# A change to a kernel

A Trainium2 kernel in raw Bass. Each change is traced through the code before it is run; then its result is given, and at the end why.

## The inputs

From the reference program:

~~~python
D_MODEL = 1024
BATCH = 1
SEQ = 256
DEPTH = 2
DEC_BATCH = 8
DEC_SEQ = 4
PAST_LEN = 2048
PAGE_SIZE = 128
D_A = 3 * D_MODEL // 8
A_HEADS = 4
A_HEAD_DIM = D_A // A_HEADS
CHUNK = 128
D_B = 3 * D_MODEL // 8
POOL_WINDOWS = (2, 4, 8, 16)
N_POOL_GROUPS = len(POOL_WINDOWS)
POOL_GD = D_B // N_POOL_GROUPS
MAX_WINDOW = max(POOL_WINDOWS)
POOL_BUF = MAX_WINDOW - 1
D_X = D_MODEL - D_A - D_B
X_HEADS = 4
X_HEAD_DIM = D_X // X_HEADS
N_MEM = 256
D_IN = 2 * D_A + D_B + D_X
D_FF = ((8 * D_MODEL // 3) + 255) // 256 * 256
N_EXPERTS = 8
TOP_K = 2
D_FF_E = 7 * D_MODEL // 2
N_DENSE = (DEPTH + 1) // 2
N_MOE = DEPTH // 2
EPS = 1e-6
kernel_name = "hybrid_gmlp_pool_memxattn_decode_step"
_drawn_inputs = setup_inputs
def setup_inputs(seed: int = 0) -> dict:
    key = jax.random.key(seed)
    ks = iter(jax.random.split(key, 32))
    f32 = jnp.float32
    def nrm(shape, scale):
        return jax.random.normal(next(ks), shape, f32) * scale
    def gain(shape):
        return 1.0 + 0.05 * jax.random.normal(next(ks), shape, f32)
    return {
        "x_prompt": nrm((BATCH, SEQ, D_MODEL), 1.0),
        "x_sample": nrm((DEC_BATCH, DEC_SEQ, D_MODEL), 1.0),
        "mem_prompt": nrm((BATCH, N_MEM, D_MODEL), 1.0),
        "state_pool": nrm((DEPTH, DEC_BATCH, POOL_BUF, D_B), 1.0),
        "cache_mem_k": nrm((DEPTH, DEC_BATCH, N_MEM, X_HEADS, X_HEAD_DIM), 1.0),
        "cache_mem_v": nrm((DEPTH, DEC_BATCH, N_MEM, X_HEADS, X_HEAD_DIM), 1.0),
        "g_mix_norm": gain((DEPTH, D_MODEL)),
        "w_in": nrm((DEPTH, D_MODEL, D_IN), D_MODEL ** -0.5),
        "g_v": gain((DEPTH, D_A)),
        "w_spatial": nrm((DEPTH, A_HEADS, CHUNK, CHUNK), 0.5 * CHUNK ** -0.5),
        "b_spatial": gain((DEPTH, A_HEADS, CHUNK)),
        "w_pool": nrm((DEPTH, N_POOL_GROUPS, POOL_GD, POOL_GD), POOL_GD ** -0.5),
        "s_pool": gain((DEPTH, D_B)),
        "g_mem": gain((DEPTH, D_MODEL)),
        "w_mem_kv": nrm((DEPTH, D_MODEL, 2 * D_X), D_MODEL ** -0.5),
        "g_group": gain((DEPTH, D_MODEL)),
        "w_out": nrm((DEPTH, D_MODEL, D_MODEL), D_MODEL ** -0.5),
        "g_ffn_norm": gain((DEPTH, D_MODEL)),
        "w_dense_gate": nrm((N_DENSE, D_MODEL, D_FF), D_MODEL ** -0.5),
        "w_dense_up": nrm((N_DENSE, D_MODEL, D_FF), D_MODEL ** -0.5),
        "w_dense_down": nrm((N_DENSE, D_FF, D_MODEL), D_FF ** -0.5),
        "w_router": nrm((N_MOE, D_MODEL, N_EXPERTS), D_MODEL ** -0.5),
        "w_moe_gate": nrm((N_MOE, N_EXPERTS, D_MODEL, D_FF_E), D_MODEL ** -0.5),
        "w_moe_up": nrm((N_MOE, N_EXPERTS, D_MODEL, D_FF_E), D_MODEL ** -0.5),
        "w_moe_down": nrm((N_MOE, N_EXPERTS, D_FF_E, D_MODEL), D_FF_E ** -0.5),
        "g_final": gain((D_MODEL,)),
    }
def setup_inputs(seed=0):
    import zlib
    import numpy as np
    out = dict(_drawn_inputs(seed))
    spreads = {}
    factors = {}
    for name, (base, spread) in spreads.items():
        noise = np.random.default_rng([zlib.crc32(name.encode()), seed]).standard_normal(out[name].shape)
        drawn = base * np.exp(spread * noise) if base else spread * noise
        out[name] = __import__('jax').numpy.asarray(drawn.astype(out[name].dtype))
    for name, factor in factors.items():
        out[name] = (out[name] * factor).astype(out[name].dtype)
    return out
~~~

## The kernel

This version passes the check below. Parts that the changes do not touch are left out, as marked.

~~~python
from contextlib import ExitStack
import concourse.bass as bass
import concourse.mybir as mybir
import numpy as np
D, SEQ, DEPTH, NREQ, REQT = 1024, 256, 2, 8, 4
DA = DB = 384
DX, HEADS, HD, NMEM = 256, 4, 64, 256
AH, AHD = 4, 96
WINDOWS, GD, PBUF = (2, 4, 8, 16), 96, 15
FF, NE, FFE = 2816, 8, 3584
EPS = 1e-6
P = 128
KD = D // P
NS = NREQ * REQT
NT = SEQ + NS
ROWS = (P, P, NS)
# ... lines 17 to 19 left out
MIX_CH = Q_CH + CK_CH + UV_CH + CV_CH + WO_CH
# ... lines 21 to 24 left out
C_UP = DEPTH * KV_CH + MIX_CH
C_DOWN = C_UP + UP_CH
C_MIX1 = C_DOWN + DOWN_CH
C_MOE = C_MIX1 + MIX_CH
C_LAYER = (DEPTH * KV_CH - KV_CH, C_MIX1 - KV_CH)
STEPS = FFE // 256
EXP_CH = 3 * STEPS
ROUND_CH = NE * EXP_CH
N_CH = C_MOE + ROUND_CH
# ... lines 34 to 39 stand in the diff
EVENTS = 8
E_MIX01, E_MIX2, E_V, E_A, E_B, E_O, E_FFN01, E_FFN2 = range(1, EVENTS + 1)
# ... lines 42 to 44 left out
def _columns():
    at, n = {}, 0
# ... lines 47 to 50 left out
        at[name] = (n, n + width)
# ... lines 52 to 58 left out
def build(nc, io):
    F, FR, I32 = mybir.dt.float32, mybir.dt.float32r, mybir.dt.int32
    ACT, ALU, AX = mybir.ActivationFunctionType, mybir.AluOpType, mybir.AxisListType
    ctx = ExitStack()
    with ctx:
        sb = lambda n, s, d=F: ctx.enter_context(nc.sbuf_tensor(n, s, d))
        sem = lambda n: ctx.enter_context(nc.semaphore(n))
# ... lines 66 to 73 left out
        ms = sb("ms", [P, NORMS, 3])
        rstd = sb("rstd", [P, NORMS, 3])
        half = sb("half", [P, 3])
        kv = sb("kv", [P, DEPTH, 2, 2 * DX])
# ... lines 78 to 83 stand in the diff
            ph = lambda n, s, d=F: room.enter_context(nc.sbuf_tensor(n, s, d))
            xn = ph("xn", [P, 3, D])
# ... lines 86 to 95 left out
            with phase() as first_half:
                ph = lambda n, s, d=F: first_half.enter_context(nc.sbuf_tensor(n, s, d))
                qs_hi = ph("qs_hi", [P, 2, NREQ * DIAG], FR)
                qs_lo = ph("qs_lo", [P, 2, NREQ * DIAG], FR)
            with phase() as second_half:
                ph = lambda n, s, d=F: second_half.enter_context(nc.sbuf_tensor(n, s, d))
# ... lines 102 to 112 left out
        with phase() as room:
            ph = lambda n, s, d=F: room.enter_context(nc.sbuf_tensor(n, s, d))
            HT_hi = ph("HT_hi", [P, NF, NT], FR)
            HT_lo = ph("HT_lo", [P, NF, NT], FR)
            sg = ph("sg", [P, 2, NT])
            hf = ph("hf", [P, 2, NT])
            yT = ph("yT", [P, 2, NT])
# ... lines 120 to 135 stand in the diff
            nfirst = ph("nfirst", [P, 3])
            left = ph("left", [P, 3, NE])
            mask = ph("mask", [P, 3, NE])
            expo = ph("expo", [P, 3, NE])
            gden = ph("gden", [P, 3])
            gate = ph("gate", [P, 3, NE])
            posm = ph("posm", [P, 3, NE])
# ... lines 143 to 148 stand in the diff
            return const[0:rows, a:b]
        ident = C("ident")
# ... lines 151 to 158 left out
        before, ones, slots = C("before"), C("ones"), C("slots")
        router = C("router").rearrange("p (k e) -> p k e", k=KD)
        at = 0
# ... lines 162 to 169 left out
        raw_full = [sem(f"raw_full{i}") for i in range(RAWS)]
        hi_ready, lo_ready, chunk_used = sem("hi_ready"), sem("lo_ready"), sem("chunk_used")
        mem_in = [sem(f"mem_in{t}") for t in range(2)]
        first_in, table_in = sem("first_in"), sem("table_in")
        const_in, state_in, x_in, gain_in = (sem(n) for n in ("const_in", "state_in", "x_in", "gain_in"))
        preset, masked, zeroed = sem("preset"), sem("masked"), sem("zeroed")
        squares, rstd_ok, rows_ok = sem("squares"), sem("rstd_ok"), sem("rows_ok")
        turned, turned_hi, turned_lo = sem("turned"), sem("turned_hi"), sem("turned_lo")
        act_chain, dve_chain, pool_chain = sem("act_chain"), sem("dve_chain"), sem("pool_chain")
        S = {n: sem(n) for n in (
            "kv_out", "q_out", "qs_out", "kT_done", "kT_out", "sc_done", "max_out", "exp_done", "smax_out",
            "sexp_done", "v_done", "vg_out", "v_out", "xb_done", "xb_out", "PT_done", "PT_out", "sPT_done",
            "sPT_out", "ug_out", "o_done", "os_rows_out", "os_done", "o_out", "dT_done", "dT_out", "mix_done", "a_out",
            "y_done", "b_out", "op_out", "tile_done", "x_mixed", "silu_out", "hf_out", "H_out", "yT_done", "yT_out",
# ... lines 184 to 190 stand in the diff
            c, row = c
            if not (isinstance(c, int) and c < RAWS):
                sp.wait_ge(lo_ready, c - RAWS + 1)
            sp.dma_start(raw[:, slot, :], io["stream"][bass.ds(row * P, P), :]).then_inc(raw_full[slot], 16)
        def split_hi(act, c, lap, slot):
            act.wait_ge(raw_full[slot], 16 * lap + 16)
            if not (isinstance(c, int) and c < SPL):
                act.wait_ge(chunk_used, c - SPL + 1)
            nc.scalar.activation(whi[:, slot % SPL, :], raw[:, slot, :], ACT.Copy).then_inc(hi_ready, 1)
# ... lines 200 to 226 left out
        def _(sp):
# ... lines 228 to 262 left out
            sp.wait_ge(S["rounds_ok"], 1)
            n_rounds = nc.sync.value_load(rounds[0:1, 0:1], min_val=1, max_val=MAX_ROUNDS)
# ... lines 265 to 271 left out
            for t in range(3):
                out = io["y_prompt"][t * P:(t + 1) * P, :] if t < 2 else io["y_sample"]
                sp.wait_ge(S["fin_out"], t + 1)
                sp.dma_start(out, xm[0:ROWS[t], t, :]).then_inc(final_stored, 16)
# ... lines 276 to 278 left out
        def _(pool):
            n_chain = [0]
            def link(ins):
                n_chain[0] += 1
                ins.then_inc(pool_chain, 1)
# ... lines 284 to 289 stand in the diff
                sums = ss
                if second is not None:
                    link(nc.gpsimd.tensor_tensor(ms[:, n, a:b], ss[:, n, a:b], ss[:, second, a:b], ALU.add))
                    sums = ms
                link(nc.gpsimd.tensor_scalar(ms[:, n, a:b], sums[:, n, a:b], 1.0 / width, EPS, ALU.mult, ALU.add))
                nc.gpsimd.tensor_tensor(rstd[:, n, a:b], ms[:, n, a:b], half[:, a:b], ALU.pow).then_inc(rstd_ok, 1)
# ... lines 296 to 303 left out
            for l in range(DEPTH):
# ... lines 305 to 327 left out
                pool.wait_ge(chunk_used, C_LAYER[l] + 10)
# ... lines 329 to 334 left out
                power(event(l, E_FFN01), N_FFN, D, 0, 2, N_FFN2)
                power(event(l, E_FFN2), N_FFN, D, 2, 3, N_FFN2)
            pool.wait_ge(turned_lo, KD * TURNS)
            pool.wait_ge(stored, 16 * (MEM_STORES + LAYER_STORES * DEPTH))
# ... lines 339 to 344 stand in the diff
        def _(act):
            n_chain = [0]
            def link(ins):
                n_chain[0] += 1
                ins.then_inc(act_chain, 1)
                act.wait_ge(act_chain, n_chain[0])
            def sum_squares(src, n, tiles=(0, 1, 2), signal=True):
# ... lines 352 to 356 left out
                if signal:
                    act.sem_inc(squares, 1)
# ... lines 359 to 390 left out
            for l in range(DEPTH):
# ... lines 392 to 421 left out
                act.wait_ge(chunk_used, c0 + 10)
# ... lines 423 to 435 left out
                act.wait_ge(chunk_used, c0 + 12)
# ... lines 437 to 441 left out
                nc.scalar.activation(ob[0:NS, 2, :], bank[7][0:NS, 0:DX], ACT.Copy).then_inc(S["o_out"], 1)
# ... lines 443 to 455 left out
                for t in range(3):
                    act.wait_ge(S["x_mixed"], 6 * l + 4 + t)
# ... lines 458 to 463 stand in the diff
                            at = C_UP + 2 + j
                            split_hi(act, c, i + at // RAWS, at % RAWS)
                            act.wait_ge(chunk_used, C_UP + RAWS * i + j + 1)
                            nc.scalar.activation(sg[:, j % 2, :], bank[2 + 2 * (j % 2)][:, 0:NT], ACT.Silu)\
                                .then_inc(S["silu_out"], 1)
                    for f in range(NF // RAWS * RAWS, NF):
                        hi_static(act, C_UP + 2 + f)
                        act.wait_ge(chunk_used, C_UP + f + 1)
                        nc.scalar.activation(sg[:, f % 2, :], bank[2 + 2 * (f % 2)][:, 0:NT], ACT.Silu)\
                            .then_inc(S["silu_out"], 1)
                    act.sem_inc(S["yT_out"], 2)
                    for i in range(DOWN_CH // RAWS):
                        for what in (2, 3, "y0", 4, "y1", 5, 6, "y2", 7, "y3"):
# ... lines 477 to 483 left out
                            if j % 2:
                                act.wait_ge(chunk_used, C_DOWN + RAWS * i + 3 * (j + 1) // 2)
# ... lines 486 to 494 left out
            act.wait_ge(S["rounds_ok"], 1)
            n_rounds = nc.scalar.value_load(rounds[0:1, 0:1], min_val=1, max_val=MAX_ROUNDS)
# ... lines 497 to 504 stand in the diff
                    act.wait_ge(S["gat_done"], 2 * q + b + 1)
                    nc.scalar.activation(gT_hi[:, j, 4 * b:4 * b + 4, :].rearrange("p a b -> p (a b)"), bank[b][:, :],
                                         ACT.Copy).then_inc(S["gat_hi"], 1)
                def silu_of(cb, s, extra=0):
                    act.wait_ge(chunk_used, cb + 3 * s - 1 + RAWS * extra)
                    nc.scalar.activation(esg[:, s % 2, :], bank[2 + s % 2][:, 0:256], ACT.Silu).then_inc(S["esilu"], 1)
                def turned_of(g0, s, extra=0):
# ... lines 512 to 518 stand in the diff
                def step(cb, lap, g0, s, extra=0):
                    silu_of(cb, s, extra)
                    hi(cb, lap, 3 * s + 2, extra)
                    turned_of(g0, s, extra)
# ... lines 523 to 529 stand in the diff
                    s = STEPS - 2
                    silu_of(cb, s)
                    hi(cb, lap, 3 * s + 2)
                    if last:
# ... lines 534 to 537 left out
                        act.wait_ge(chunk_used, cb + EXP_CH - 2)
# ... lines 539 to 543 left out
                    hi(cb, lap, 3 * s + 3)
                    hi(cb, lap, 3 * s + 4)
# ... lines 546 to 559 stand in the diff
                    gathered_hi(q, 0, b)
                hi(cb, lap, 1)
                act.wait_ge(chunk_used, cb)
                step(cb, lap, g0, 0)
                step(cb, lap, g0, 1)
                with nc.scalar.Fori(0, NE // 2 - 1) as pair:
                    for j in range(2):
                        expert(2 * pair + j, j, False)
# ... lines 568 to 574 stand in the diff
            V = nc.vector
            n_chain = [0]
            def link(ins):
                n_chain[0] += 1
                ins.then_inc(dve_chain, 1)
                dve.wait_ge(dve_chain, n_chain[0])
# ... lines 581 to 587 left out
            def turn_lo(l, which, n_tok, blocks=range(KD)):
                for k in blocks:
                    dve.wait_ge(turned_hi, KD * use(l, which) + k + 1)
                    V.scalar_tensor_tensor(out=hT_lo[:, k, 0:n_tok], in0=bank[k % 2][:, 0:n_tok],
                                           scalar=gains[:, l, which, k:k + 1], in1=hT_hi[:, k, 0:n_tok].bitcast(F),
                                           op0=ALU.mult, op1=ALU.subtract).then_inc(turned_lo, 1)
# ... lines 594 to 608 left out
            for l in range(DEPTH):
# ... lines 610 to 731 left out
                if l == 0:
                    dve.sem_inc(S["H_out"], 2)
                    def hidden(f, j):
                        dve.wait_ge(S["silu_out"], f + 1)
                        up_ps = bank[3 + 2 * (j % 2)][:, 0:NT]
                        at = bass.ds(f * NT, NT)
                        V.tensor_tensor(HT_hi[:, :, :].rearrange("p a b -> p (a b)")[:, at], sg[:, j % 2, :], up_ps, ALU.mult)
                        V.tensor_tensor(hf[:, j % 2, :], sg[:, j % 2, :], up_ps, ALU.mult).then_inc(S["hf_out"], 1)
# ... lines 740 to 750 left out
                    dve.sem_inc(S["x_dense"], 2)
                    with V.Fori(0, DOWN_CH // RAWS) as i:
                        for what in (2, 3, 4, "x0", 5, 6, "x1", 7, "x2", "x3"):
                            if isinstance(what, int):
                                at = C_DOWN + what
                                split_lo(dve, at + RAWS * i, at % RAWS)
                            else:
                                j = int(what[1])
                                dve.wait_ge(S["y_turned"], 4 * i + j + 1)
                                for t0, t1, r in ((0, 2, P), (2, 3, NS)):
                                    at = x[0:r, t0:t1, bass.ds((4 * i + j) * P, P)]
                                    last = V.tensor_tensor(at, at, bank[j % 2][0:r, t0 * P:t1 * P]
                                                           .rearrange("p (t d) -> p t d", d=P), ALU.add)
# ... lines 764 to 769 stand in the diff
            def gather_rows(t):
                r = ROWS[t]
                V.scalar_tensor_tensor(out=xm[0:r, t, :], in0=x[0:r, t, :], scalar=rstd[0:r, N_FFN, t:t + 1],
# ... lines 773 to 778 stand in the diff
            link(last)
            for t in range(3):
                last = V.max(top[0:ROWS[t], t, :], logits[0:ROWS[t], t, :])
            link(last)
# ... lines 783 to 814 left out
            for t in range(3):
                r = ROWS[t]
                last = V.tensor_scalar(posm[0:r, t, :], mask[0:r, t, :], FAR, -FAR, ALU.mult, ALU.add)
            link(last)
            dve.wait_ge(S["pos_done"], 1)
            for t in range(3):
# ... lines 821 to 826 stand in the diff
            V.tensor_tensor(rounds[:, :], over[:, 0:1], over[:, 1:2], ALU.add).then_inc(S["rounds_ok"], 1)
            dve.sem_inc(S["x_added"], 2)
            dve.wait_ge(S["rounds_ok"], 1)
            gather_rows(2)
            n_rounds = V.value_load(rounds[0:1, 0:1], min_val=1, max_val=MAX_ROUNDS)
# ... lines 832 to 854 stand in the diff
                        .then_inc(S["eh_out"], 1)
                def turned_of(g0, s, extra=0):
                    dve.wait_ge(S["eT_hi_out"], g0 + s + 1 + 2 * extra)
# ... lines 858 to 876 stand in the diff
                    lo(cb, 3 * s + 2, extra)
                    turned_of(g0, s, extra)
# ... lines 879 to 890 stand in the diff
                    if last:
                        turned_of(g0, s)
# ... lines 893 to 900 stand in the diff
                    gathered_lo(q + 1, 1 - j, 1)
                    lo(cb, 3 * s + 3)
                    lo(cb, 3 * s + 4)
                    s = STEPS - 1
                    hidden_of(g0, s)
# ... lines 906 to 936 stand in the diff
                with V.Fori(0, NE // 2 - 1) as pair:
# ... lines 938 to 941 left out
                V.tensor_scalar(posm[:, :, :], posm[:, :, :], -float(P), None, ALU.add).then_inc(S["pos_moved"], 1)
                dve.wait_ge(S["pos_moved"], r + 1)
            dve.wait_ge(gain_in, 32)
            for t in range(3):
                rr = ROWS[t]
                dve.wait_ge(rstd_ok, event(DEPTH, 1 + t))
                V.scalar_tensor_tensor(out=xm[0:rr, t, :], in0=x[0:rr, t, :], scalar=rstd[0:rr, N_MEM, t:t + 1],
                                       in1=g_rows[0:rr, :], op0=ALU.mult, op1=ALU.mult).then_inc(S["fin_out"], 1)
        @block.tensor
        def _(pe):
            T = nc.tensor
# ... lines 953 to 994 left out
            for l in range(DEPTH):
# ... lines 996 to 1039 left out
                for k in (5, 6, 7):
                    ms_ = rows_times(c0 + 6, 3 * (k - 5), 3, k, 0, False, k == 7)
# ... lines 1042 to 1239 left out
            pe.wait_ge(S["rounds_ok"], 1)
            pe.wait_ge(S["xm_out"], 2)
            pe.wait_ge(S["xm_tile1_out"], 1)
            n_rounds = T.value_load(rounds[0:1, 0:1], min_val=1, max_val=MAX_ROUNDS)
# ... lines 1244 to 1259 stand in the diff
                    last.then_inc(S["selT_done"], 1)
                def gate_up(cb, off, s, half_, j, extra=0):
# ... lines 1262 to 1266 left out
                    m.then_inc(chunk_used, 1)
# ... lines 1268 to 1272 left out
                def down(cb, g0, off, s, extra=0):
                    pe.wait_ge(lo_ready, cb + off + 1 + RAWS * extra)
                    pe.wait_ge(S["eT_out"], g0 + s + 1 + 2 * extra)
                    for b in range(2):
                        for n in range(2):
                            m = mm3(bank[6 + n][:, :], eT_hi[:, s % 2, b, :], eT_lo[:, s % 2, b, :],
# ... lines 1279 to 1292 stand in the diff
                    turn_hidden(g0, s, extra)
# ... lines 1294 to 1300 stand in the diff
                    s = STEPS - 2
                    if last:
# ... lines 1303 to 1349 stand in the diff
                step(cb, g0, 1, 0)
                with T.Fori(0, NE // 2 - 1) as pair:
# ... lines 1352 to 1398 left out
    put("slots", np.tile(np.arange(P, dtype=np.float32), (P, 1)))
    put("router", v["w_router"][0].reshape(KD, P, NE).transpose(1, 0, 2))
    return table
def _layer_tables(v):
    small = np.zeros((NS, DEPTH, AH, NS), np.float32)
    for b in range(NREQ):
        at = slice(b * REQT, (b + 1) * REQT)
        small[at, :, :, at] = v["w_spatial"][:, :, :REQT, :REQT].transpose(3, 0, 1, 2)
    out = np.zeros((DEPTH, P, N_LAYER), np.float32)
    at = 0
# ... lines 1409 to 1490 left out
~~~

## The check

Each version is built for the chip and then run in the instruction-level simulator with its race detector on. The run must end, and the outputs must be finite and agree with the reference within bounds. A version can fail by a data race, a semaphore race, a deadlock, NaN or inf, wrong values, a read of memory that it has not written, or a refusal by the build. The simulator fills memory that was never written with NaN and refuses most reads of bytes that still belong to an earlier tile.

## Change 1, to the kernel above

~~~diff
--- before.py
+++ after.py
@@ -34,6 +34,8 @@
 DIAG = P + HEADS * REQT
 MAX_ROUNDS = -(-NT // P)
 FAR = 8192.0
+SLOTS = MAX_ROUNDS * P
+Y_ROWS = (NE - 1) * SLOTS
 NEVER = -3.0e38
 NORMS = 8
 N_MEM, N_MIX, N_V, N_A, N_B, N_O, N_FFN, N_FFN2 = range(NORMS)
@@ -78,6 +80,9 @@
         rt_hi = sb("rt_hi", [P, KD, NE], FR)
         rt_lo = sb("rt_lo", [P, KD, NE], FR)
         junk = sb("junk", [P, D], mybir.dt.bfloat16)
+        zero = sb("zero", [P, 256])
+        x_slots = nc.dram_tensor("x_slots", [NE * SLOTS, D], F, kind="Internal").ap()
+        y_slots = nc.dram_tensor("y_slots", [Y_ROWS + P, D], F, kind="Internal").ap()
         def phase():
             return ExitStack()
         with phase() as room:
@@ -120,16 +125,15 @@
         with phase() as room:
             ph = lambda n, s, d=F: room.enter_context(nc.sbuf_tensor(n, s, d))
             xm = ph("xm", [P, 3, D])
+            rows_e = ph("rows_e", [P, D])
             gT_hi = ph("gT_hi", [P, 2, KD, P], FR)
             gT_lo = ph("gT_lo", [P, 2, KD, P], FR)
             sel = ph("sel", [P, 3, P])
-            selT = ph("selT", [P, 2, NT], FR)
+            selT = ph("selT", [P, NT], FR)
             esg = ph("esg", [P, 2, 256])
             eh = ph("eh", [P, 2, 256])
             eT_hi = ph("eT_hi", [P, 2, 2, P], FR)
             eT_lo = ph("eT_lo", [P, 2, 2, P], FR)
-            y_hi = ph("y_hi", [P, D], FR)
-            y_lo = ph("y_lo", [P, D], FR)
             logitsT = ph("logitsT", [NE, NT])
             logits = ph("logits", [P, 3, NE])
             top = ph("top", [P, 3, 8])
@@ -143,6 +147,28 @@
             cmax = ph("cmax", [1, 1])
             over = ph("over", [1, 2])
             rounds = ph("rounds", [1, 1], I32)
+            base = ph("base", [P, NE])
+            key = ph("key", [P, 3, NE])
+            best = ph("best", [P, 3, 8])
+            tick = ph("tick", [P, 3])
+            pick = ph("pick", [P, 2, 3, NE])
+            weigh = ph("weigh", [P, 2, 3, NE])
+            place = ph("place", [P, 2, 3, NE])
+            at_pos = ph("at_pos", [P, 2, 3])
+            at_gate = ph("at_gate", [P, 2, 3])
+            at_row = ph("at_row", [P, 2, 3])
+            kept = ph("kept", [P, 2, 3])
+            in_round = ph("in_round", [P, 2, 3])
+            to_row = ph("to_row", [P, 2, 3], I32)
+            from_row = ph("from_row", [P, 2, 3], I32)
+            with phase() as last_half:
+                ph = lambda n, s, d=F: last_half.enter_context(nc.sbuf_tensor(n, s, d))
+                got = ph("got", [P, 3, D])
+            with phase() as last_half:
+                ph = lambda n, s, d=F: last_half.enter_context(nc.sbuf_tensor(n, s, d))
+                y_rows = ph("y_rows", [P, D])
+                y_hi = ph("y_hi", [P, D], FR)
+                y_lo = ph("y_lo", [P, D], FR)
         bank = [ctx.enter_context(nc.psum_tensor(f"bank{i}", [P, 512], F)) for i in range(8)]
         def C(name, rows=P):
             a, b = COL[name]
@@ -184,7 +210,10 @@
             "y_turned", "x_dense", "rt_out", "xm_out", "xm_tile1_out", "logit_done", "logitT_out", "logit_turned",
             "logit_out", "exp2_out", "pos_in", "pos_done", "rounds_ok", "pos_moved", "sel_out",
             "selT_done", "selT_out", "gat_done", "gat_hi", "gat_lo", "esilu", "eh_out", "eT_done", "eT_hi_out", "eT_out",
-            "y_hi_out", "y_out", "scat_done", "x_added", "fin_out")}
+            "y_hi_out", "y_out", "y_last_out", "scat_done", "x_added", "fin_out",
+            "to_row_out", "from_row_out", "got_added", "zero_set")}
+        zero_filled, x_spread, rows_in, y_saved, got_in = (
+            sem(n) for n in ("zero_filled", "x_spread", "rows_in", "y_saved", "got_in"))
         stored, final_stored = sem("stored"), sem("final_stored")
         block = ctx.enter_context(nc.Block())
         def load_chunk(sp, c, slot):
@@ -284,6 +313,7 @@
                 pool.wait_ge(pool_chain, n_chain[0])
             nc.gpsimd.memset(ss[:, :, :], 1.0)
             nc.gpsimd.memset(half[:, :], -0.5).then_inc(preset, 1)
+            nc.gpsimd.memset(zero[:, :], 0.0).then_inc(S["zero_set"], 1)
             pool.wait_ge(preset, 1)
             def power(done, n, width, a=0, b=3, second=None):
                 pool.wait_ge(squares, done)
@@ -339,6 +369,32 @@
             pool.wait_ge(gain_in, 16)
             link(nc.gpsimd.tensor_scalar(xm[:, 1, :], x[:, 1, :], rstd[:, N_FFN, 1:2], None, ALU.mult))
             nc.gpsimd.tensor_tensor(xm[:, 1, :], xm[:, 1, :], g_rows, ALU.mult).then_inc(S["xm_tile1_out"], 1)
+            pool.wait_ge(zero_filled, 32)
+            pool.wait_ge(S["xm_out"], 2)
+            pool.wait_ge(S["xm_tile1_out"], 1)
+            pool.wait_ge(S["to_row_out"], 1)
+            for j in range(2):
+                for t in range(3):
+                    r = ROWS[t]
+                    nc.gpsimd.indirect_dma_start(
+                        out=x_slots, out_offset=bass.IndirectOffsetOnAxis(ap=to_row[0:r, j, t:t + 1], axis=0),
+                        in_=xm[0:r, t, :], in_offset=None).then_inc(x_spread, 16)
+            pool.wait_ge(S["rounds_ok"], 1)
+            n_rounds = nc.gpsimd.value_load(rounds[0:1, 0:1], min_val=1, max_val=MAX_ROUNDS)
+            with nc.gpsimd.Fori(0, n_rounds) as r:
+                for j in range(2):
+                    if j == 0:
+                        pool.wait_ge(S["from_row_out"], r + 1)
+                        pool.wait_ge(y_saved, r * (16 * (NE - 1)) + 16 * NE)
+                    else:
+                        pool.wait_ge(S["got_added"], r * 6 + 3)
+                    nc.gpsimd.tensor_tensor(tick[:, :], half[:, :], half[:, :], ALU.mult)
+                    for t in range(3):
+                        rr = ROWS[t]
+                        nc.gpsimd.indirect_dma_start(
+                            out=got[0:rr, t, :], out_offset=None, in_=y_slots,
+                            in_offset=bass.IndirectOffsetOnAxis(ap=from_row[0:rr, j, t:t + 1], axis=0))\
+                            .then_inc(got_in, 16)
             for t in range(3):
                 power(event(DEPTH, 1 + t), N_MEM, D, t, t + 1)
         @block.scalar
@@ -458,6 +514,13 @@
                     sum_squares(x[:, :, 512:D], N_FFN2, (t,), signal=t > 0)
                 turn_hi(l, G_FFN, NT)
                 if l == 0:
+                    act.wait_ge(S["zero_set"], 1)
+                    blank = zero.rearrange("p (a d) -> p a d", a=1)
+                    nc.scalar.dma_start(x_slots.rearrange("(p a) (b d) -> p (a b) d", p=P, b=4),
+                                        blank.to_broadcast([P, NE * SLOTS // P * 4, D // 4])).then_inc(zero_filled, 16)
+                    nc.scalar.dma_start(y_slots[Y_ROWS:Y_ROWS + P, :].rearrange("p (b d) -> p b d", b=4),
+                                        blank.to_broadcast([P, 4, D // 4])).then_inc(zero_filled, 16)
+                    act.sem_inc(y_saved, 16)
                     with nc.scalar.Fori(0, NF // RAWS) as i:
                         for j in range(RAWS):
                             c = C_UP + 2 + RAWS * i + j
@@ -497,8 +560,10 @@
             with nc.scalar.Fori(0, n_rounds) as r:
                 def regs(e):
                     q = nc.scalar.snap(r * NE + e)
-                    return (q, nc.scalar.snap(q * EXP_CH + (C_MOE + 2)),
+                    return (q, nc.scalar.snap(r * (NE - 1) + e), nc.scalar.snap(q * EXP_CH + (C_MOE + 2)),
                             nc.scalar.snap(q * (EXP_CH // RAWS) + C_MOE // RAWS), nc.scalar.snap(q * STEPS))
+                def slot_rows(e):
+                    return bass.ds(nc.scalar.snap(r * P + e * SLOTS), P)
                 def hi(cb, lap, off, extra=0):
                     split_hi(act, cb + off + RAWS * extra, lap + (off + 2) // RAWS + extra, (off + 2) % RAWS)
                 def gathered_hi(q, j, b):
@@ -512,7 +577,15 @@
                     act.wait_ge(S["eT_done"], g0 + s + 1 + 2 * extra)
                     nc.scalar.activation(eT_hi[:, s % 2, :, :].rearrange("p a b -> p (a b)"), bank[4 + s % 2][:, 0:256],
                                          ACT.Copy).then_inc(S["eT_hi_out"], 1)
+                def y_left_of(w, cb):
+                    act.wait_ge(chunk_used, cb + EXP_CH)
+                    act.wait_ge(y_saved, w * 16 + 16)
+                    nc.scalar.activation(y_rows[:, 0:512], bank[6][:, :], ACT.Copy).then_inc(S["y_out"], 1)
+                def save_y(e, w):
+                    act.wait_ge(S["y_out"], w * 2 + 2)
+                    nc.scalar.dma_start(y_slots[slot_rows(e), :], y_rows[:, :]).then_inc(y_saved, 16)
                 def y_hi_of():
+                    act.wait_ge(S["got_added"], r * 6 + 6)
                     for n in range(2):
                         nc.scalar.activation(y_hi[:, n * 512:(n + 1) * 512], bank[6 + n][:, :], ACT.Copy)\
                             .then_inc(S["y_hi_out"], 1)
@@ -523,7 +596,10 @@
                     hi(cb, lap, 3 * s + 3, extra)
                     hi(cb, lap, 3 * s + 4, extra)
                 def expert(e, j, last):
-                    q, cb, lap, g0 = regs(e)
+                    q, w, cb, lap, g0 = regs(e)
+                    if not last:
+                        act.wait_ge(x_spread, 16 * 6)
+                        nc.scalar.dma_start(rows_e[:, :], x_slots[slot_rows(e + 1), :]).then_inc(rows_in, 16)
                     with nc.scalar.Fori(0, STEPS // 2 - 2) as p:
                         step(cb, lap, g0, 2, p)
                         step(cb, lap, g0, 3, p)
@@ -546,14 +622,14 @@
                     step(cb, lap, g0, s + 1)
                     s = STEPS
                     silu_of(cb, s)
-                    act.wait_ge(chunk_used, cb + EXP_CH)
-                    y_hi_of()
+                    y_left_of(w, cb)
                     hi(cb, lap, 3 * s + 2)
+                    save_y(e, w)
                     turned_of(g0, s)
                     hi(cb, lap, 3 * s + 3)
                     hi(cb, lap, 3 * s + 4)
                     step(cb, lap, g0, s + 1)
-                q, cb, lap, g0 = regs(0)
+                q, w, cb, lap, g0 = regs(0)
                 for off in (-2, -1, 0):
                     hi(cb, lap, off)
                 for b in range(2):
@@ -568,7 +644,7 @@
                 for j in range(2):
                     expert(NE - 2 + j, j, j == 1)
             for t in range(3):
-                act.wait_ge(S["x_added"], n_rounds * (6 * NE) + (2 if t == 2 else 0))
+                act.wait_ge(S["x_added"], n_rounds * 6 + (2 if t == 2 else 0))
                 sum_squares(x, N_MEM, (t,))
         @block.vector
         def _(dve):
@@ -764,6 +840,8 @@
                                 last.then_inc(S["x_dense"], 1)
             V.memset(logits[:, :, :], 0.0)
             V.memset(mask[:, :, :], 0.0)
+            V.memset(gate[:, :, :], 0.0)
+            V.tensor_scalar(base[:, :], slots[:, 0:NE], float(SLOTS), 1.0, ALU.mult, ALU.add)
             V.memset(posm[:, :, :], -FAR)
             dve.wait_ge(S["logit_done"], 1)
             V.tensor_copy(logitsT[:, :], bank[2][0:NE, 0:NT]).then_inc(S["logitT_out"], 1)
@@ -773,6 +851,7 @@
                                        in1=g_rows[0:r, :], op0=ALU.mult, op1=ALU.mult).then_inc(S["xm_out"], 1)
             dve.wait_ge(gain_in, 16)
             gather_rows(0)
+            V.memset(xm[:, 2, :], 0.0)
             dve.wait_ge(S["logit_turned"], 1)
             for t in range(3):
                 last = V.tensor_copy(logits[0:ROWS[t], t, :], bank[4][0:ROWS[t], t * NE:(t + 1) * NE])
@@ -821,6 +900,16 @@
                 r = ROWS[t]
                 last = V.tensor_tensor(posm[0:r, t, :], posm[0:r, t, :], bank[3][0:r, t * NE:(t + 1) * NE], ALU.add)
             link(last)
+            for t in range(3):
+                last = V.tensor_tensor(key[:, t, :], posm[:, t, :], base[:, :], ALU.add)
+            link(last)
+            link(V.tensor_tensor(key[:, :, :], key[:, :, :], mask[:, :, :], ALU.mult))
+            for t in range(3):
+                last = V.max(best[:, t, :], key[:, t, :])
+            link(last)
+            for j in range(2):
+                last = V.tensor_scalar(to_row[:, j, :], best[:, :, j], -1.0, None, ALU.add)
+            last.then_inc(S["to_row_out"], 1)
             link(V.reduce_max(cmax[:, :], bank[3][0:1, 3 * NE:4 * NE], AX.X))
             V.tensor_scalar(over[:, 0:1], cmax[:, :], float(P), 1.0, ALU.is_gt, ALU.add)
             link(V.tensor_scalar(over[:, 1:2], cmax[:, :], float(2 * P), None, ALU.is_gt))
@@ -832,23 +921,55 @@
             with V.Fori(0, n_rounds) as r:
                 def regs(e):
                     q = V.snap(r * NE + e)
-                    return q, V.snap(q * EXP_CH + (C_MOE + 2)), V.snap(q * STEPS)
+                    return q, V.snap(r * (NE - 1) + e), V.snap(q * EXP_CH + (C_MOE + 2)), V.snap(q * STEPS)
                 def lo(cb, off, extra=0):
                     split_lo(dve, cb + off + RAWS * extra, (off + 2) % RAWS)
                 def select(e):
                     for t in range(3):
-                        rr = ROWS[t]
-                        last = V.tensor_scalar(sel[0:rr, t, :], slots[0:rr, :], posm[0:rr, t, bass.ds(e, 1)], None,
-                                               ALU.is_equal)
+                        last = V.tensor_scalar(sel[:, t, :], slots[:, :], posm[:, t, e:e + 1], None, ALU.is_equal)
                     last.then_inc(S["sel_out"], 1)
+                def choices():
+                    for j in range(2):
+                        for t in range(3):
+                            last = V.tensor_scalar(pick[:, j, t, :], key[:, t, :], best[:, t, j:j + 1], None, ALU.is_equal)
+                    link(last)
+                    for j in range(2):
+                        V.tensor_tensor(weigh[:, j, :, :], pick[:, j, :, :], gate[:, :, :], ALU.mult)
+                        last = V.tensor_tensor(place[:, j, :, :], pick[:, j, :, :], posm[:, :, :], ALU.mult)
+                    link(last)
+                    V.reduce_sum(at_gate[:, :, :].rearrange("p j t -> p (j t)"),
+                                 weigh[:, :, :, :].rearrange("p j t e -> p (j t) e"), AX.X)
+                    last = V.reduce_sum(at_pos[:, :, :].rearrange("p j t -> p (j t)"),
+                                        place[:, :, :, :].rearrange("p j t e -> p (j t) e"), AX.X)
+                    link(last)
+                def rows_of_choices():
+                    V.tensor_scalar(in_round[:, :, :], at_pos[:, :, :], 0.0, None, ALU.is_ge)
+                    for j in range(2):
+                        last = V.tensor_scalar(kept[:, j, :], best[:, :, j], float(Y_ROWS), None, ALU.is_le)
+                    link(last)
+                    link(V.scalar_tensor_tensor(out=kept[:, :, :], in0=at_pos[:, :, :], scalar=float(P), in1=kept[:, :, :],
+                                                op0=ALU.is_lt, op1=ALU.mult))
+                    link(V.tensor_tensor(kept[:, :, :], kept[:, :, :], in_round[:, :, :], ALU.mult))
+                    for j in range(2):
+                        last = V.scalar_tensor_tensor(out=at_row[:, j, :], in0=best[:, :, j], scalar=-float(Y_ROWS + 1),
+                                                      in1=kept[:, j, :], op0=ALU.add, op1=ALU.mult)
+                    link(last)
+                    V.tensor_scalar(from_row[:, :, :], at_row[:, :, :], float(Y_ROWS), None, ALU.add)\
+                        .then_inc(S["from_row_out"], 1)
+                def add_got(j, t):
+                    rr = ROWS[t]
+                    if t == 0:
+                        dve.wait_ge(got_in, r * 96 + 48 * (j + 1))
+                    V.scalar_tensor_tensor(out=x[0:rr, t, :], in0=got[0:rr, t, :], scalar=at_gate[0:rr, j, t:t + 1],
+                                           in1=x[0:rr, t, :], op0=ALU.mult, op1=ALU.add).then_inc(S["got_added"], 1)
                 def gathered_lo(q, j, b):
                     dve.wait_ge(S["gat_hi"], 2 * q + b + 1)
                     V.tensor_tensor(gT_lo[:, j, 4 * b:4 * b + 4, :].rearrange("p a b -> p (a b)"), bank[b][:, :],
                                     gT_hi[:, j, 4 * b:4 * b + 4, :].rearrange("p a b -> p (a b)").bitcast(F), ALU.subtract)\
                         .then_inc(S["gat_lo"], 1)
-                def keep_selT(q, j):
-                    dve.wait_ge(S["selT_done"], q + 1)
-                    V.tensor_copy(selT[:, j, :], bank[0][:, 0:NT]).then_inc(S["selT_out"], 1)
+                def keep_selT():
+                    dve.wait_ge(S["selT_done"], r + 1)
+                    V.tensor_copy(selT[:, :], bank[0][:, 0:NT]).then_inc(S["selT_out"], 1)
                 def hidden_of(g0, s, extra=0):
                     dve.wait_ge(S["esilu"], g0 + s + 1 + 2 * extra)
                     V.tensor_tensor(eh[:, s % 2, :], esg[:, s % 2, :], bank[2 + s % 2][:, 256:512], ALU.mult)\
@@ -858,19 +979,23 @@
                     V.tensor_tensor(eT_lo[:, s % 2, :, :].rearrange("p a b -> p (a b)"), bank[4 + s % 2][:, 0:256],
                                     eT_hi[:, s % 2, :, :].rearrange("p a b -> p (a b)").bitcast(F), ALU.subtract)\
                         .then_inc(S["eT_out"], 1)
-                def y_lo_of(q):
+                def y_right_of(w, cb):
+                    dve.wait_ge(chunk_used, cb + EXP_CH)
+                    dve.wait_ge(y_saved, w * 16 + 16)
+                    V.tensor_copy(y_rows[:, 512:D], bank[7][:, :]).then_inc(S["y_out"], 1)
+                def y_lo_of():
                     for n in range(2):
-                        dve.wait_ge(S["y_hi_out"], 2 * q + n + 1)
+                        dve.wait_ge(S["y_hi_out"], r * 2 + n + 1)
                         last = V.tensor_tensor(y_lo[:, n * 512:(n + 1) * 512], bank[6 + n][:, :],
                                                y_hi[:, n * 512:(n + 1) * 512].bitcast(F), ALU.subtract)
-                    last.then_inc(S["y_out"], 1)
-                def add(q, e, *ms_):
+                    last.then_inc(S["y_last_out"], 1)
+                def add(e, *ms_):
                     for m in ms_:
                         t, n = m // 2, m % 2
                         rr = ROWS[t]
-                        dve.wait_ge(S["scat_done"], 6 * q + m + 1)
+                        dve.wait_ge(S["scat_done"], r * 6 + m + 1)
                         at = x[0:rr, t, n * 512:(n + 1) * 512]
-                        V.scalar_tensor_tensor(out=at, in0=bank[n][0:rr, :], scalar=gate[0:rr, t, bass.ds(e, 1)], in1=at,
+                        V.scalar_tensor_tensor(out=at, in0=bank[n][0:rr, :], scalar=gate[0:rr, t, e:e + 1], in1=at,
                                                op0=ALU.mult, op1=ALU.add).then_inc(S["x_added"], 1)
                 def step(cb, g0, s, extra=0):
                     hidden_of(g0, s, extra)
@@ -879,12 +1004,21 @@
                     lo(cb, 3 * s + 3, extra)
                     lo(cb, 3 * s + 4, extra)
                 def expert(e, j, last):
-                    q, cb, g0 = regs(e)
-                    if not last:
-                        select(e + 1)
-                    with V.Fori(0, STEPS // 2 - 2) as p:
-                        step(cb, g0, 2, p)
-                        step(cb, g0, 3, p)
+                    q, w, cb, g0 = regs(e)
+                    if last:
+                        for s in range(2, STEPS - 2):
+                            step(cb, g0, s)
+                            if s in (4, 5, 6):
+                                add_got(0, s - 4)
+                            if s in (9, 10, 11):
+                                add_got(1, s - 9)
+                    else:
+                        if isinstance(e, int):
+                            choices()
+                            select(e + 1)
+                        with V.Fori(0, STEPS // 2 - 2) as p:
+                            step(cb, g0, 2, p)
+                            step(cb, g0, 3, p)
                     s = STEPS - 2
                     hidden_of(g0, s)
                     lo(cb, 3 * s + 2)
@@ -893,8 +1027,9 @@
                         lo(cb, 3 * s + 3)
                         hidden_of(g0, s + 1)
                         turned_of(g0, s + 1)
-                        y_lo_of(q)
-                        add(q, e, 0, 1, 2, 3, 4, 5)
+                        y_lo_of()
+                        dve.wait_ge(S["got_added"], r * 6 + 6)
+                        add(e, 0, 1, 2, 3, 4, 5)
                         return
                     gathered_lo(q + 1, 1 - j, 0)
                     turned_of(g0, s)
@@ -906,31 +1041,29 @@
                     lo(cb, 3 * s + 2)
                     turned_of(g0, s)
                     lo(cb, 3 * s + 3)
-                    keep_selT(q + 1, 1 - j)
+                    if isinstance(e, int):
+                        keep_selT()
+                        rows_of_choices()
                     lo(cb, 3 * s + 4)
                     s = STEPS
                     hidden_of(g0, s)
-                    y_lo_of(q)
+                    y_right_of(w, cb)
                     lo(cb, 3 * s + 2)
                     turned_of(g0, s)
                     lo(cb, 3 * s + 3)
-                    add(q, e, 0, 1)
                     lo(cb, 3 * s + 4)
                     s = STEPS + 1
                     hidden_of(g0, s)
                     lo(cb, 3 * s + 2)
-                    add(q, e, 2, 3)
                     turned_of(g0, s)
                     lo(cb, 3 * s + 3)
-                    add(q, e, 4, 5)
                     lo(cb, 3 * s + 4)
                 select(0)
-                q, cb, g0 = regs(0)
+                q, w, cb, g0 = regs(0)
                 for off in (-2, -1, 0):
                     lo(cb, off)
                 for b in range(2):
                     gathered_lo(q, 0, b)
-                keep_selT(q, 0)
                 lo(cb, 1)
                 step(cb, g0, 0)
                 step(cb, g0, 1)
@@ -1244,16 +1377,18 @@
             with T.Fori(0, n_rounds) as r:
                 def regs(e):
                     q = T.snap(r * NE + e)
-                    return q, T.snap(q * EXP_CH + (C_MOE + 2)), T.snap(q * STEPS)
+                    return q, T.snap(r * (NE - 1) + e), T.snap(q * EXP_CH + (C_MOE + 2)), T.snap(q * STEPS)
                 def gather(b):
                     for k in range(4 * b, 4 * b + 4):
                         for t in range(3):
-                            rr = ROWS[t]
-                            last = T.matmul(bank[b][:, (k % 4) * P:(k % 4 + 1) * P], xm[0:rr, t, k * P:(k + 1) * P],
-                                            sel[0:rr, t, :], start=t == 0, stop=t == 2)
+                            last = T.matmul(bank[b][:, (k % 4) * P:(k % 4 + 1) * P], xm[:, t, k * P:(k + 1) * P],
+                                            sel[:, t, :], start=t == 0, stop=t == 2)
                     last.then_inc(S["gat_done"], 1)
-                def turn_sel(q):
-                    pe.wait_ge(S["gat_lo"], 2 * q + 2)
+                def turn_rows(b):
+                    for k in range(4 * b, 4 * b + 4):
+                        last = T.transpose(bank[b][:, (k % 4) * P:(k % 4 + 1) * P], rows_e[:, k * P:(k + 1) * P], ident)
+                    last.then_inc(S["gat_done"], 1)
+                def turn_sel():
                     for t in range(3):
                         rr = ROWS[t]
                         last = T.transpose(bank[0][:, t * P:t * P + rr], sel[0:rr, t, :], ident[0:rr, 0:rr])
@@ -1279,14 +1414,14 @@
                                     blk(whi, off + 2, 8 * b + 4 * n, 4), blk(wlo, off + 2, 8 * b + 4 * n, 4),
                                     s % STEPS == 0 and b == 0, s == STEPS - 1 and b == 1, skip_group_check=True)
                     m.then_inc(chunk_used, 1)
-                def scatter(q, j, *ms_):
+                def scatter(*ms_):
                     for m_ in ms_:
                         t, n = m_ // 2, m_ % 2
                         rr = ROWS[t]
-                        pe.wait_ge(S["x_added"], 6 * q + m_ + 1)
-                        T.matmul(bank[n][0:rr, :], selT[:, j, t * P:t * P + rr], y_hi[:, n * 512:(n + 1) * 512],
+                        pe.wait_ge(S["x_added"], r * 6 + m_ + 1)
+                        T.matmul(bank[n][0:rr, :], selT[:, t * P:t * P + rr], y_hi[:, n * 512:(n + 1) * 512],
                                  start=True, stop=False)
-                        T.matmul(bank[n][0:rr, :], selT[:, j, t * P:t * P + rr], y_lo[:, n * 512:(n + 1) * 512],
+                        T.matmul(bank[n][0:rr, :], selT[:, t * P:t * P + rr], y_lo[:, n * 512:(n + 1) * 512],
                                  start=False, stop=True).then_inc(S["scat_done"], 1)
                 def step(cb, g0, s, j, extra=0):
                     gate_up(cb, 3 * s, s + 1, 0, j, extra)
@@ -1294,7 +1429,7 @@
                     gate_up(cb, 3 * s + 1, s + 1, 1, j, extra)
                     down(cb, g0, 3 * s + 2, s, extra)
                 def expert(e, j, last):
-                    q, cb, g0 = regs(e)
+                    q, w, cb, g0 = regs(e)
                     with T.Fori(0, STEPS // 2 - 2) as p:
                         step(cb, g0, 2, j, p)
                         step(cb, g0, 3, j, p)
@@ -1303,47 +1438,42 @@
                         step(cb, g0, s, j)
                         turn_hidden(g0, s + 1)
                         down(cb, g0, 3 * s + 3, s + 1)
-                        pe.wait_ge(S["y_out"], q + 1)
-                        pe.wait_ge(S["selT_out"], q + 1)
-                        scatter(q, j, 0, 1, 2, 3, 4, 5)
+                        pe.wait_ge(S["y_last_out"], r + 1)
+                        pe.wait_ge(S["selT_out"], r + 1)
+                        scatter(0, 1, 2, 3, 4, 5)
                         return
-                    pe.wait_ge(S["sel_out"], q + 2)
-                    pe.wait_ge(S["selT_out"], q + 1)
-                    pe.wait_ge(S["x_added"], 6 * q + 2)
-                    gather(0)
+                    pe.wait_ge(rows_in, w * 16 + 16)
+                    turn_rows(0)
                     gate_up(cb, 3 * s, s + 1, 0, j)
                     turn_hidden(g0, s)
-                    gather(1)
+                    turn_rows(1)
                     gate_up(cb, 3 * s + 1, s + 1, 1, j)
                     down(cb, g0, 3 * s + 2, s)
                     s = STEPS - 1
                     pe.wait_ge(S["gat_lo"], 2 * q + 4)
                     gate_up(cb, 3 * s, s + 1, 0, 1 - j)
                     turn_hidden(g0, s)
-                    turn_sel(q + 1)
+                    if isinstance(e, int):
+                        pe.wait_ge(S["sel_out"], r * 2 + 2)
+                        turn_sel()
                     gate_up(cb, 3 * s + 1, s + 1, 1, 1 - j)
                     down(cb, g0, 3 * s + 2, s)
                     s = STEPS
                     gate_up(cb, 3 * s, s + 1, 0, 1 - j)
                     turn_hidden(g0, s)
                     gate_up(cb, 3 * s + 1, s + 1, 1, 1 - j)
-                    pe.wait_ge(S["y_out"], q + 1)
-                    pe.wait_ge(S["selT_out"], q + 2)
-                    scatter(q, j, 0, 1)
+                    pe.wait_ge(S["y_out"], w * 2 + 2)
                     down(cb, g0, 3 * s + 2, s)
                     s = STEPS + 1
                     gate_up(cb, 3 * s, s + 1, 0, 1 - j)
-                    scatter(q, j, 2, 3)
                     turn_hidden(g0, s)
                     gate_up(cb, 3 * s + 1, s + 1, 1, 1 - j)
-                    scatter(q, j, 4, 5)
                     down(cb, g0, 3 * s + 2, s)
-                q, cb, g0 = regs(0)
-                pe.wait_ge(S["sel_out"], q + 1)
-                pe.wait_ge(S["x_added"], 6 * q + 2)
+                q, w, cb, g0 = regs(0)
+                pe.wait_ge(S["sel_out"], r * 2 + 1)
+                pe.wait_ge(S["x_added"], r * 6 + 2)
                 gather(0)
                 gather(1)
-                turn_sel(q)
                 gate_up(cb, -2, 0, 0, 0)
                 gate_up(cb, -1, 0, 1, 0)
                 step(cb, g0, 0, 0)
~~~

### Trace

1. The diff, hunk by hunk.
- Constants `SLOTS` = 3·128 = 384 and `Y_ROWS` = 7·384 = 2688.
- New `zero` tile; DRAM `x_slots` [3072, 1024] and `y_slots` [2816, 1024].
- MoE room: `rows_e`, a single `selT`, routing tiles; `got` overlays `y_rows`/`y_hi`/`y_lo`.
- New semaphores `y_last_out`, `to_row_out`, `from_row_out`, `got_added`, `zero_set`, `zero_filled`, `x_spread`, `rows_in`, `y_saved`, `got_in`.
- Pool: zero memset, six indirect scatters, a round loop of indirect gathers.
- ACT: zero fills, `rows_e` loads, `y_left_of`, `save_y`, a changed `y_hi_of`, final `x_added` count n·6.
- DVE: memsets, `key`/`best`/`to_row`, `choices`, `rows_of_choices`, `add_got`, `y_right_of`; scatter adds only in the last expert.
- PE: `turn_rows` replaces `gather` except in the prologue, `turn_sel` moves to expert 6, `scatter` only in expert 7; `turn_sel` loses its `gat_lo` wait.

2. Routing arithmetic. `base` = 384e+1, `key` = (pos+384e+1)·mask, so a chosen expert gives at least 1 and any other gives 0. `best[...,0:2]` are the two chosen ones, and `to_row` = best−1 = 384e+pos. In `slot_rows(e)`, round 1, expert 3 begins at 128+1152 = 1280, which holds positions 128..255 of expert 3. This agrees. Expert 7 has best ≥ 2689, so `is_le` 2688 drops it to the blank row 2688, and `scatter` serves it. For rows 32..127 of tile 2 the mask is 0 and `at_pos` is a negative sum, so they also go to the blank row. The values hold.

3. Who writes the widened `xm[:, 2, :]` and `sel[:, t, :]`? `V.memset(xm[:, 2, :], 0.0)` precedes `gather_rows(2)`, with links between them, and PE waits `xm_out` 2. `posm` is preset to −FAR on all partitions, so `sel` is 0 there. No NaN enters through that door.

4. Is `y_saved` sound? It starts at 16 by `act.sem_inc(y_saved, 16)`. Save w waits `y_out` 2w+2, and the producers wait 16w+16. Round 0 ends at 16+112 = 128, and Pool waits 0+16·8 = 128. Round 1 ends at 240 and Pool waits 112+128 = 240. Only one save is in flight at a time. The Trainium skill's DMA page asks for a semaphore that is 0 at its first DMA use; this one is not, a risk that remains but with exact counts. `y_out` gets one increment each from ACT and DVE per w, and neither can run ahead of save w, so 2w+2 needs both.

5. Does `got` collide with its overlay? Pool's gather needs the last save of the round (`y_rows` free) and `from_row_out` r+1. DVE reaches that increment in round 1 only after `add` waited on all six `scat_done` of round 0, so the `y_hi`/`y_lo` reads are over. In the other direction ACT waits `got_added` 6r+6 before `y_hi_of`. The second gather batch waits `got_added` 6r+3, and the `got_in` waits of 96r+48 and 96r+96 count whole batches. That overlay closes.

6. `rows_e`: load w+1 is issued in expert e, and PE waits `rows_in` 16w+16. The former contents were read by `turn_rows` of the preceding expert; ACT already waited `gat_done` for those in `gathered_hi`. The source rows exist after `x_spread` 96, which follows `zero_filled` 32. The six scatters name distinct rows, two per token. Closed on the real indices.

7. Which experts are Python ints? The `Fori` runs pair = 0..2, so e = 0..5 are expressions; 6 and 7 are ints. So `select(7)`, `choices`, `turn_sel` and `keep_selT` run once a round, in expert 6. `sel_out` is 2r+1 at the prologue and 2r+2 in expert 6, `selT_done` is r+1. `gat_done` gets 2+7·2 = 16 a round, matching 2q+b+1 with q = 8r+e.

8. Now the removed block in the PE prologue. Before the change the order was `gather(0)`, `gather(1)`, `turn_sel(q)`, `gate_up(cb, -2, 0, 0, 0)`. `turn_sel` began with `pe.wait_ge(S["gat_lo"], 2 * q + 2)`. That wait protected bank 0 against the readers in `gathered_hi`/`gathered_lo`, and at the same time made PE hold until `gT_hi[:, 0]` and `gT_lo[:, 0]` were complete. Is it replaced? The new prologue is `pe.wait_ge(S["sel_out"], r * 2 + 1)`, `pe.wait_ge(S["x_added"], r * 6 + 2)`, `gather(0)`, `gather(1)`, `gate_up(cb, -2, 0, 0, 0)`. No `gat_lo` wait stands there. The other one, `pe.wait_ge(S["gat_lo"], 2 * q + 4)`, is in `expert`, after 13 steps have already used the operand.

9. Could a wait inside `gate_up` save it? Five of its lines are left out. Its arguments are `cb, off, s, half_, j, extra`; the gathered operand's count 2q+2 is not passed, and the caller for later experts places the `gat_lo` wait outside. A chunk wait on `lo_ready` does not help: DVE issues `for off in (-2, -1, 0): lo(cb, off)` first and only then `gathered_lo(q, 0, b)`. So `lo_ready` for offset −2 can be met while no byte of `gT_lo[:, 0]` has been written. `hi_ready` likewise comes from ACT's `hi(cb, lap, off)` loop ahead of `gathered_hi(q, 0, b)`.

10. By numbers, r = 0, q = 0: PE finishes `gather(1)` and raises `gat_done` to 2. ACT must then copy bank 1 to `gT_hi[:, 0, 4:8]` (`gat_hi` 2), and DVE must subtract into `gT_lo[:, 0, 4:8]` (`gat_lo` 2). PE meanwhile goes straight into the gate matmuls for chunks −2 and −1 with j = 0, which read `gT_hi[:, 0]` and `gT_lo[:, 0]`; those for −1 read these slices. The write and the read are on different engines with no semaphore path between them. The next trip where DVE's order forces completion is chunk offset 1, since `lo(cb, 1)` follows `gathered_lo`; `gate_up` of −2 and −1 come before it. In round 1 the same slots hold expert 6's rows (j alternates, so 6 used slot 0), which would be silently multiplied instead.

11. Bank 0 afterwards: the first `turn_rows(0)` comes in expert 0 at s = 12, after chunks whose `lo_ready` follows `gathered_lo`, so that reuse is ordered. The exposure is the gathered operand alone.

12. Remaining places: `zero.rearrange` and `to_broadcast` are builder helpers, with nothing printed against them. The MoE room sums to about 56 KB against 57,600 bytes for the `HT` room, so space growth is small. No cycle appears: the saves that expert 7's `got_added` needs are all issued earlier, in experts 0 to 6.

13. Weighing: the dropped `gat_lo` wait leaves PE reading `gT_hi`/`gT_lo` while ACT and DVE write them, in every round and on every schedule without an ordering edge. Stale or unwritten bytes and wrong values would only be its consequences. The non-zero start of `y_saved` and the indirect scatters rank below. The forecast is a data race at the first `gate_up` of the round loop.

Verdict before the run: it fails with a data race (chance of passing: 6 in 100).

### Result

The version read memory that it had not written, or went out of bounds.

~~~text
RuntimeError: Attempt to read data for sbuf tensor gT_lo (id: 48) accessed memory that's potentially conflicting with
  - table (line 89, 
~~~

## Trying a fix

Steps 8 to 10 found this fault: the message, cut off after `table (line 89,`, refuses a read of `gT_lo` (id 48) whose bytes still belong to the earlier tile `table`. The repair supplies the lost `gat_lo` wait at `2 * q + 2` before the first `gate_up`.

~~~diff
--- before.py
+++ after.py
@@ -1475,4 +1475,5 @@
                 gather(0)
                 gather(1)
+                pe.wait_ge(S["gat_lo"], 2 * q + 2)
                 gate_up(cb, -2, 0, 0, 0)
                 gate_up(cb, -1, 0, 1, 0)
~~~

DVE raises `gat_lo` only after `gat_hi`, so the wait covers both halves of both operands in slot 0. With q = 8r the count is 16r + 2, and its producers need only `gather(0)` and `gather(1)`, both already issued, so no cycle arises. Later increments follow PE's own `turn_rows`. The remaining risk is a second fault in the unexercised DRAM path: overlapping indirect scatters, or the nonzero start of `y_saved`. A pass is likelier than not. Chance of passing: 80 in 100.

The patched version failed with a data race.

~~~text
RaceCondition: Single-core race (core 0)
WRITE(tick) without proper synchronization with prior op WRITE(tick) which is Pool instruction #93, but this WRITE is only synchronized with Pool instructions through #86.
Prior Instruction I-610 :  PL TensorTensor wait:S[y_saved]>=R[Pool_tmp_607] out=[dt.float32@tick_set:[[3, 128], [1, 3]]] in=[dt.float32@half_set:[[3, 128], [1, 3]], dt.float32@half_set:[[3, 128], [1, 3]]] op=AluOpType.mult 
Current Instruction I-625 :  PL TensorTensor wait:S[got_added]>=R[Pool_tmp_622] out=[dt.float32@tick_set:[[3, 128], [1, 3]]] in=[dt.float32@half_set:[[3, 128], [1, 3]], dt.float32@half_set:[[3, 128], [1, 3]]] op=AluOpType.mult 
~~~

### A second try, on top of the first

The first fault is gone: no `gT_lo` read is refused, and a race it hid now shows. Instruction I-610 writes `tick` as Pool instruction #93 under the `y_saved` wait. I-625 writes `tick` again under the `got_added` wait, with Pool synchronised only through #86. The `tensor_tensor` that change 1 added raises nothing, and the gathers behind `got_added` prove no Pool completion. A repair can give each `tick` write an increment and make the next write wait for it. Waiting before the write keeps the gathers' own waits unchanged. The same slip stands in DVE: `choices` and `rows_of_choices` call `link` seven times inside the round loop, but `n_chain[0]` is a build-time count, so those waits hold nothing back from round 1 on.

~~~diff
--- before.py
+++ after.py
@@ -212,5 +212,5 @@
             "selT_done", "selT_out", "gat_done", "gat_hi", "gat_lo", "esilu", "eh_out", "eT_done", "eT_hi_out", "eT_out",
             "y_hi_out", "y_out", "y_last_out", "scat_done", "x_added", "fin_out",
-            "to_row_out", "from_row_out", "got_added", "zero_set")}
+            "to_row_out", "from_row_out", "got_added", "zero_set", "ticked")}
         zero_filled, x_spread, rows_in, y_saved, got_in = (
             sem(n) for n in ("zero_filled", "x_spread", "rows_in", "y_saved", "got_in"))
@@ -389,5 +389,6 @@
                     else:
                         pool.wait_ge(S["got_added"], r * 6 + 3)
-                    nc.gpsimd.tensor_tensor(tick[:, :], half[:, :], half[:, :], ALU.mult)
+                    pool.wait_ge(S["ticked"], r * 2 + j)
+                    nc.gpsimd.tensor_tensor(tick[:, :], half[:, :], half[:, :], ALU.mult).then_inc(S["ticked"], 1)
                     for t in range(3):
                         rr = ROWS[t]
@@ -923,4 +924,8 @@
                     q = V.snap(r * NE + e)
                     return q, V.snap(r * (NE - 1) + e), V.snap(q * EXP_CH + (C_MOE + 2)), V.snap(q * STEPS)
+                def link(ins):
+                    n_chain[0] += 1
+                    ins.then_inc(dve_chain, 1)
+                    dve.wait_ge(dve_chain, r * 7 + n_chain[0])
                 def lo(cb, off, extra=0):
                     split_lo(dve, cb + off + RAWS * extra, (off + 2) % RAWS)
~~~

Before each write `ticked` must reach 2r + j, exactly the number of earlier `tick` writes, so every write is ordered after the one before and the first passes at zero. The DVE chain grows by seven a round, three links in `choices` and four in `rows_of_choices`, so round 0 keeps its counts. New risks are one more semaphore, more register waits, and a further race in the indirect transfers that this one hid. A pass remains likelier than not. Chance of passing: 77 in 100.

The patched version passed the check.

The first patch's run shows the `gat_lo` wait clearing the first report, and the last run shows the second patch clearing the other; the patched version was not run on a chip. The `ticked` count orders the reported write-after-write. No printed line reads `tick`, and each write stores the same product of `half` with itself, so for that tile the patch only quiets the check. The DVE `link` hunk was not tested alone; no run shows a second round. The first forecast's "need only `gather(0)` and `gather(1)`" is false: `lo(cb, off)` for three offsets precedes `gathered_lo`. Whether those splits can all run before the first `gate_up` rests on `SPL`, whose line is left out; that no deadlock came is shown by the run alone.

## Why change 1 failed

The first fault falls under the check's refusal to read bytes of an earlier tile. Before the change, the `gat_lo` wait at the head of `turn_sel(q)` stood ahead of the first `gate_up`. The lines of `gate_up` that read the operand are left out, but the wait added ahead of its first call removed the report.

The second rule is the race detector's: Pool's program order does not order two compute writes of the same bytes; a wait on a completed increment or an explicit drain must. `tick` was new and had neither.

A chip could be harmed by the first fault (not run): the Trainium skill's overview page says engines synchronize only through semaphores, so the matmul could use stale bytes.

The trace in hindsight. Steps 8 to 10 found the missing wait and the right instructions. Step 13 then went wrong with "Stale or unwritten bytes and wrong values would only be its consequences" and forecast a data race. Step 10 named the old contents of the slot only for round 1, expert 6's rows. No step asked what lies there in round 0, where `gT_lo` had never been written and its room reuses an earlier phase's space.

Step 10 also undercounted. It put only the `gate_up` calls of -2 and -1 before the ordered offset 1, but `step(cb, g0, 0, 0)` first calls `gate_up` at offset 0, and `lo` of 0 also precedes `gathered_lo`. Three calls are exposed.

The race on `tick` went unseen. Step 1 lists the Pool round loop and step 5 follows its gathers, but no step looks at the `tensor_tensor` between the waits and the gathers, nor at `link` inside the DVE round loop.

Step 12's "about 56 KB" is low: the printed MoE tiles come to 58,780 bytes, above the 57,600 of the `HT` room, though the build of the patched version accepted it.

To carry over. When a change removes a helper that began with a semaphore wait, list every later reader that the wait also protected. If the first such read precedes any write of a tile in reused space, expect the never-written or earlier-tile refusal ahead of a race report. In a new loop on an engine other than PE, check also that each repeated write is ordered after the one before by an explicit drain or by a wait on an increment that follows its completion, directly or through another engine, and that a count waited for grows with the round.
